# A change to a kernel

A Trainium2 kernel in raw Bass. Each change is traced through the code before it is run; then its result is given, and at the end why.

## The inputs

From the reference program:

~~~python
D_MODEL = 1024
BATCH = 1
SEQ = 512
DEPTH = 1
CHUNK = 64
EPS = 1e-6
MLA_HEADS = 8
MLA_Q_RANK = 384
MLA_KV_RANK = 256
MLA_NOPE = 64
MLA_ROPE = 32
MLA_V = 64
MLA_QK = MLA_NOPE + MLA_ROPE
ROPE_THETA = 10000.0
Q_BLOCK = 128
RWKV_HEADS = 8
RWKV_HEAD = 64
RWKV_DIM = RWKV_HEADS * RWKV_HEAD
W_LORA = 64
A_LORA = 64
G_LORA = 128
LN_X_EPS = 64e-5
MIX_WIDTH = MLA_HEADS * MLA_V + RWKV_DIM
MLA_COLS = MLA_Q_RANK + MLA_KV_RANK + MLA_ROPE
RWKV_COLS = 3 * RWKV_DIM + W_LORA + A_LORA + G_LORA
IN_COLS = MLA_COLS + RWKV_COLS
MLA_SPLITS = (MLA_Q_RANK, MLA_Q_RANK + MLA_KV_RANK)
RWKV_SPLITS = (RWKV_DIM, 2 * RWKV_DIM, 3 * RWKV_DIM, 3 * RWKV_DIM + W_LORA, 3 * RWKV_DIM + W_LORA + A_LORA)
PEER_HEADS = 8
N_KEYS = 128
N_EXPERTS = N_KEYS * N_KEYS
PEER_DQ = 256
PEER_DHALF = PEER_DQ // 2
PEER_TOPK = 16
TOK_BLOCK = 128
CONV_CH = D_MODEL // 2
CONV_K = 31
CONV_GROUPS = 8
POOL_CH = D_MODEL // 2
POOL_WINDOWS = (2, 4, 8, 16)
N_POOL_GROUPS = len(POOL_WINDOWS)
FFN_K = 3
def setup_inputs(seed=0):
    out = dict(first_inputs(seed))
    for name, value in second_inputs(seed + 1).items():
        if name != "x":
            out[name + "_2"] = value
    return out
def setup_inputs(seed=0):
    import zlib
    import numpy as np
    out = dict(_drawn_inputs(seed))
    spreads = {}
    factors = {'g_cq': 2.83,
     'g_qnorm': 2.874,
     'g_knorm': 3.053,
     'g_attn_out': 9.706,
     'w2': 2.963,
     'a0': 2.846,
     'ln_x_w': 14.013,
     'ln_x_b': 13.756,
     'g_ffn': 8.037,
     'b_ada_2': 8.0,
     'b_dw_a_2': 8.0,
     'ln_a_g_2': 200.0,
     'ln_a_b_2': 200.0,
     'pool_scale_2': 164.107,
     'ln1_b_2': 2.854,
     'b_dw_f_2': 27.502,
     'ln2_b_2': 2.831}
    for name, (base, spread) in spreads.items():
        noise = np.random.default_rng([zlib.crc32(name.encode()), seed]).standard_normal(out[name].shape)
        drawn = base * np.exp(spread * noise) if base else spread * noise
        out[name] = __import__('jax').numpy.asarray(drawn.astype(out[name].dtype))
    for name, factor in factors.items():
        out[name] = (out[name] * factor).astype(out[name].dtype)
    return out
~~~

## The kernel

This version passes the check below. Parts that the changes do not touch are left out, as marked.

~~~python
from contextlib import ExitStack
import numpy as np
import concourse.bass as bass
from concourse import mybir
ALU = mybir.AluOpType
ACT = mybir.ActivationFunctionType
F32 = mybir.dt.float32
I32 = mybir.dt.int32
U32 = mybir.dt.uint32
AX = mybir.AxisListType.X
P = 128
S = 512
NT = S // P
D = 1024
KD = D // P
EPS = 1e-6
LN_EPS = 1e-5
H = 8
DQK = 96
DN = 64
DR = 32
HALF = DR // 2
QR = 384
KVR = 256
MLA_COLS = QR + KVR + DR
RD = 512
RM = RD // P
LN_X_EPS = 64e-5
KAPPA = float(np.exp(-0.5))
LEVELS = 7
NK = 128
TOPK = 16
NSEL = H * TOPK
RING = 8
CONV_K = 31
POOL = (2, 4, 8, 16)
D_FF = 2816
NF = D_FF // P
ALPHA = 2.0 ** 0.25
ADA_EARLY = 4
ADD_AT, NORM_AT, TURN_AT, EXP_AT = 2, (6, 10, 14), 24, 112
STEPS = 32
SELECT_AT = [15 + 3 * i for i in range(STEPS)]
GATES_AT = 120
CH = 4096
NWR = 3
JOBS = [
    ("hT", 4, 4), ("pm", 4, 4), ("cT", 3, 2), ("q", 4, 4), ("kv", 4, 4), ("qkT", 12, 8),
    ("att", 40, 64), ("pr", 2, 0), ("lora", 12, 0), ("kn", 0, 4), ("bonus", 0, 1),
    ("tok", 4, 8),
    ("inv0", 28, 48), ("inv1", 28, 48), ("chain", 12, 28),
    ("yT", 8, 4), ("wo", 4, 12), ("pq", 8, 8), ("s", 16, 0), ("ada", 8, 0),
    ("modc", 0, 1), ("acc", 8, 8), ("in2", 24, 4), ("ln", 0, 2), ("pw", 0, 8),
    ("yb", 0, 8), ("wout", 4, 12), ("up", 44, 0), ("down", 4, 4), ("end", 0, 0),
]
FIRST_A, FIRST_D = {}, {}
_a = _d = 0
for _name, _na, _nd in JOBS:
    FIRST_A[_name], FIRST_D[_name] = _a, _d
    _a, _d = _a + _na, _d + _nd
PR_EARLY, PR_IN_ATT = 4, 12
def pr_after(u):
    m = PR_EARLY + (u - 2) // 3
    return m if (u - 2) % 3 == 0 and PR_EARLY <= m < PR_IN_ATT else None
def unit_job(u):
    return FIRST_A["att"] + u + sum(pr_after(v) is not None for v in range(u))
def pr_job(m):
    if m < PR_EARLY:
        return FIRST_A["qkT"] + m
    return FIRST_A["att"] + 4 * (m - PR_EARLY) + 3 if m < PR_IN_ATT else FIRST_A["pr"] + m - PR_IN_ATT
def _cols(items):
    at, n = {}, 0
    for name, w in items:
        at[name] = (n, n + w)
        n += w
    return at, n
CONST, NCONST = _cols([("ident", P), ("ones", P), ("zero", P), ("lowrow", P), ("negrow", P),
                       ("level", LEVELS * P), ("strict", P), ("incl", P), ("heads", P), ("head2", 2),
                       ("invfreq", HALF), ("iota", TOPK), ("cnt", 4 * 16)])
VECS = [("g_mix", 8), ("mu", 14), ("g_cq", 3), ("g_ckv", 2), ("w0", 4), ("a0", 4), ("k_k", 4), ("k_a", 4),
        ("r_k", 4), ("c", 8), ("b_mod", 32), ("w_conv", 4 * CONV_K), ("b_conv", 4), ("ln_a_g", 4),
        ("ln_a_b", 4), ("pool_scale", 8), ("w_ff", 44 * 3), ("b_ff", 44)]
VEC, NVEC = _cols(VECS)
ROW1, NROW1 = _cols([("g_q", DQK), ("g_k", DQK), ("g_attn", RD), ("ln_x_w", RD), ("ln_x_b", RD)])
ROW2, NROW2 = _cols([("b_g1", D), ("b_g2", D), ("ln1_g", D), ("ln1_b", D), ("ln2_g", D), ("ln2_b", D)])
def constants():
    c = np.zeros((P, NCONST), np.float32)
    def put(name, v):
        a, b = CONST[name]
        c[:, a:b] = v
    i, j = np.arange(P)[:, None], np.arange(P)[None, :]
    put("ident", i == j)
    put("ones", 1.0)
    lev = [((j & (1 << l)) > 0) & ((i & (1 << l)) == 0) & ((i >> (l + 1)) == (j >> (l + 1)))
           for l in range(LEVELS)]
    put("level", np.concatenate(lev, 1))
    put("strict", i < j)
    put("incl", i <= j)
    put("heads", (i // 64) == (j // 64))
# ... lines 100 to 107 left out
def build(nc, x, pos, cst, vec, row1, gffn, row2, w_in, w_uq, w_uk, w_uv, lora, w_o, w_pq, keys, uv,
          w_ada, w_in2, w_pw, w_pool, w_out, w_up, w_down, out):
    with ExitStack() as ctx:
        def sb(name, shape, dt=F32):
            return ctx.enter_context(nc.sbuf_tensor(name, shape, dt))
        X = sb("X", [P, NT, D])
        HN = sb("HN", [P, NT, D])
        HT = sb("HT", [P, KD, S])
        WR = sb("WR", [P, NWR, CH])
        AR = sb("AR", [P, 22784])
        C = sb("C", [P, NCONST])
        V = sb("V", [P, NVEC])
        RW = sb("RW", [P, 2048])
        SC = sb("SC", [P, 1240])
        PA = ctx.enter_context(nc.psum_tensor("PA", [P, 4, 512], F32))
        PD = ctx.enter_context(nc.psum_tensor("PD", [P, 4, 512], F32))
        def cc(name):
            return C[:, CONST[name][0]:CONST[name][1]]
        def vv(name, m=None):
            a, b = VEC[name]
            return V[:, a:b] if m is None else V[:, a + m:a + m + 1]
        def r1(name):
            return RW[:, ROW1[name][0]:ROW1[name][1]]
        def ar(a, n, *dims):
            v = AR[:, a:a + n]
            if len(dims) == 1:
                return v.rearrange("p (a b) -> p a b", a=dims[0])
            if len(dims) == 2:
                return v.rearrange("p (a b c) -> p a b c", a=dims[0], b=dims[1])
            return v
        ident = cc("ident")
        LV = cc("level").rearrange("p (l n) -> p l n", l=LEVELS)
        names = ["a_full", "a_free", "d_full", "d_free", "dve", "act",
                 "in_x", "in_const", "in_gffn", "in_row2", "out_done",
                 "xn", "xn2", "xn3", "xn4",
                 "cn", "qk_normed", "smax", "probs", "raw_used", "lora_in", "prt",
                 "kx_sq", "rkk", "rexp", "rhat",
                 "ct", "x1t", "tmid", "ycomb",
                 "topk", "idx", "dots", "geluv", "gates", "gelu", "gated", "diag", "uv_used", "csil",
                 "bufs", "conv", "convsq", "silu_in", "silu", "pooled", "merged",
                 "lnx", "upraw_used", "gelu_in", "ff", "fin", "row2free",
                 "peer_clear", "sscan", "Lm", "ffgelu", "var", "rstd"]
        s = {}
        for nm in names:
            s[nm] = ctx.enter_context(nc.semaphore(nm))
        w_sem = [ctx.enter_context(nc.semaphore(f"w_slot{i}")) for i in range(NWR)]
        uv_full = [ctx.enter_context(nc.semaphore(f"uv_full{i}")) for i in range(RING)]
        n = {nm: 0 for nm in names}
        def tell(ins, name):
            n[name] += 1
            ins.then_inc(s[name], 1)
        QK = ar(0, 6144).rearrange("p (t g d) -> p t g d", t=NT, g=2 * H)
        QKT = ar(6144, 8192, 2 * H)
        VA = ar(14336, 2048, NT)
        CT = ar(16384, 2560, 5)
        PM = ar(18944, 2688, NT)
        PB = ar(18944, 1024, 2)
        PT = ar(19968, 1024, 2)
        RT, KT, VT, LT = (ar(2048 * i, 2048, 4) for i in range(4))
        SG, CS, AT, KK, GT, E1, E2 = (ar(2048 * i, 2048, 4) for i in range(4, 11))
        RAW = ar(16384, 4 * 513, 4)
        VTOK = HT[:, 0:4, :]
        KTOK, BTOK = SG, CS
        MT, CTL, XI, ZI = VT, LT, E1, E2
        def XT(h):
            return HT[:, 4 + h, :] if h < 4 else WR[:, 0, 512 * (h - 4):512 * (h - 4) + 512]
        MATS = [ar(4096, 3072).rearrange("p (m h n) -> p m h n", m=3, h=H),
                ar(18432, 3072).rearrange("p (m h n) -> p m h n", m=3, h=H)]
        FS = [ar(4096 + 3072, 1024, 2), ar(18432 + 3072, 1024, 2)]
        UV = AR[:, 0:RING * 2048].rearrange("p (r n) -> p r n", r=RING)
        QPT = ar(0, 8192, 16)
        SS = [HT[:, 0:4, :].rearrange("p a b -> p (a b)"), HT[:, 4:8, :].rearrange("p a b -> p (a b)"),
              ar(16384, 2048), ar(18432, 2048)]
        CAND = ar(20480, 2048)
        GF = ar(20480, 1024)
        SGA = ar(0, 2048, 4)
        PO = ar(0, 2048, 4)
        YAP = ar(2048, 4 * 542, 4)
        UP = ar(4216, 4 * 528, 4)
        CV = ar(6328, 2048, 4)
        GA = ar(8376, 4096, 8)
        GB = ar(12472, 4096, 8)
        R2 = ar(16600, NROW2)
        MG = HT
        EQ = VT
        SILU = ar(8192, 1024, 8)
        MODROW = ar(9216, 4096)
        FT = ar(0, NF * S, NF)
        HT4 = ar(11264, 4096, 8)
        UR = HN.rearrange("p a b -> p (a b)")[:, 0:4 * 514].rearrange("p (a b) -> p a b", a=4)
        UC = HT[:, 0:4, :]
        sc_at = [0]
        def small(w, dt=F32):
            a = sc_at[0]
            sc_at[0] += w
            assert sc_at[0] <= 1240, sc_at[0]
            v = SC[:, a:a + w]
            return v if dt is F32 else v.bitcast(dt)
# ... lines 206 to 219 left out
        tmid = small(512)
# ... lines 221 to 227 left out
        DG = lvl[:, 0:1024].rearrange("p (r n) -> p r n", r=RING)
        GATE = lvl[:, 1024:1280].rearrange("p (r n) -> p r n", r=2)
        IDX = C[:, CONST["lowrow"][0]:CONST["negrow"][1]].rearrange("p (r n) -> p r n", r=2).bitcast(U32)
        DOT = small(RING)
        GEL = small(RING)
        csil2 = small(8)
        ffst = small(14 * NT)
        chunks = []
        def col_chunk(w, c0, w_cols, chan, job, k=KD):
            chunks.append((k * w_cols, w[:, c0:c0 + w_cols].rearrange("(k p) n -> p k n", p=P), k, chan, job))
        col_chunk(w_in, 0, 512, "a", FIRST_A["pm"] + 3)
# ... lines 239 to 267 left out
        s_down = ctx.enter_context(nc.semaphore("down_chunk"))
        CNUM = {}
        at = 0
# ... lines 271 to 276 left out
        def chunk(pe, number, k=None):
            cols, _, kk, _, _ = chunks[number]
            pe.wait_ge(w_sem[number % NWR], 16 * (number // NWR + 1))
            return WR[:, number % NWR, 0:cols].rearrange("p (k n) -> p k n", k=k or kk)
        block = ctx.enter_context(nc.Block())
        @block.sync
        def _(sp):
# ... lines 284 to 289 left out
            def load(i):
                cols, src, k, _, _ = chunks[i]
                if i >= NWR:
                    _, _, _, chan, job = chunks[i - NWR]
                    if chan == "down":
                        sp.wait_ge(s_down, job + 1)
                    else:
                        sp.wait_ge(s[chan + "_full"], job + 1)
                dst = WR[:, i % NWR, 0:cols]
                if len(src.shape) == 3:
                    dst = dst.rearrange("p (k n) -> p k n", k=k)
                sp.dma_start(dst, src).then_inc(w_sem[i % NWR], 16)
            for i in range(len(chunks)):
                load(i)
                if i == CNUM["pq"]:
                    sp.wait_ge(s["d_free"], FIRST_D["wo"])
                    sp.dma_start(GF, gffn).then_inc(s["in_gffn"], 16)
                if i == CNUM["wout"]:
# ... lines 308 to 314 left out
        def _(pe):
            cnt = {"a": 0, "d": 0}
            def bank(chan):
                j = cnt[chan]
                cnt[chan] += 1
                if j >= 4:
                    pe.wait_ge(s[chan + "_free"], j - 3)
                return (PA if chan == "a" else PD)[:, j % 4, :]
            def full(chan, ins):
                ins.then_inc(s[chan + "_full"], 1)
            def transposes(chan, srcs, rows=P, cols=P):
                b = bank(chan)
                for i, src in enumerate(srcs):
                    ins = nc.tensor.transpose(b[0:cols, rows * i:rows * i + rows], src, ident[0:rows, 0:rows])
                full(chan, ins)
            def product(chan, pairs, w=512, rows=P):
                b = bank(chan)[0:rows, 0:w]
                for i, (lhsT, rhs) in enumerate(pairs):
                    ins = nc.tensor.matmul(b, lhsT, rhs, start=(i == 0), stop=(i == len(pairs) - 1))
                full(chan, ins)
            def turn_block(ready, t, chans):
                pe.wait_ge(s[ready], t + 1)
                for i in range(2):
                    transposes(chans[i], [HN[:, t, P * k:P * k + P] for k in range(4 * i, 4 * i + 4)])
            def turn(ready, count=1):
                for k in range(KD):
                    if k == 0:
                        pe.wait_ge(s[ready], NT * count)
                    transposes("ad"[k % 2], [HN[:, t, P * k:P * k + P] for t in range(NT)])
            pe.wait_ge(s["in_const"], 64)
            turn("xn")
            pe.wait_ge(s["a_free"], FIRST_A["pm"])
            pe.wait_ge(s["d_free"], FIRST_D["pm"])
            w0_, w1_ = chunk(pe, 0), chunk(pe, 1)
            for t in range(NT):
# ... lines 350 to 355 left out
            pe.wait_ge(s["a_free"], FIRST_A["q"])
            pe.wait_ge(s["d_free"], FIRST_D["q"])
            uq = chunk(pe, CNUM["uq"])
            for t in range(NT):
# ... lines 360 to 366 left out
            def projection(m):
                w = chunk(pe, CNUM["pr"] + m // 4)
                product("a", [(w[:, k, P * (m % 4):P * (m % 4) + P], HT[:, k, :]) for k in range(KD)])
# ... lines 370 to 374 left out
            pe.wait_ge(s["a_free"], FIRST_A["att"])
            pe.wait_ge(s["d_free"], FIRST_D["att"])
            units = [(t, h) for t in range(NT) for h in range(H)]
            for u in range(len(units) + 2):
# ... lines 379 to 390 left out
                if u >= 2:
                    t, h = units[u - 2]
                    pe.wait_ge(s["d_free"], FIRST_D["att"] + (1 if u == 2 else 2 * (u - 2)))
                    product("d", [(PT[:, (u - 2) % 2, P * j:P * j + P], VA[:, j, 64 * h:64 * h + 64])
                                  for j in range(t + 1)], 64)
# ... lines 396 to 419 left out
            for t in range(NT):
                transposes("d", [VT[:, m, P * t:P * t + P] for m in range(4)])
            pe.wait_ge(s["rhat"], 4)
            for t in range(NT):
                transposes("a", [KT[:, m, P * t:P * t + P] for m in range(4)])
                transposes("d", [AT[:, m, P * t:P * t + P] for m in range(4)])
            for grp in range(2):
                fa, fd = FIRST_A[f"inv{grp}"], FIRST_D[f"inv{grp}"]
                if grp == 0:
                    pe.wait_ge(s["a_free"], fa)
                    pe.wait_ge(s["d_free"], fd)
                for q in range(4):
                    h = 4 * grp + q
                    o = 64 * (h % 2)
                    b = bank("d")
                    for c in range(NT):
                        sl = slice(P * c, P * c + P)
                        ins = nc.tensor.matmul(b[:, sl], AT[o:o + 64, h // 2, sl], KK[o:o + 64, h // 2, sl],
                                               start=True, stop=True)
                    full("d", ins)
                for q in range(4):
                    pe.wait_ge(s["x1t"], 4 * grp + q + 1)
                    transposes("a", [XT(4 * grp + q)[:, P * c:P * c + P] for c in range(NT)])
                for lev in range(1, LEVELS):
                    last = lev == LEVELS - 1
                    for q in range(4):
                        if lev == 1:
                            pe.wait_ge(s["a_free"], fa + q + 1)
                        else:
                            pe.wait_ge(s["d_free"], fd + 4 + 8 * (lev - 2) + 2 * q + 2)
                        pe.wait_ge(s["ct"], 24 * grp + 4 * (lev - 1) + q + 1)
                        b = bank("a")
                        for c in range(NT):
                            sl = slice(P * c, P * c + P)
                            ins = nc.tensor.matmul(b[:, sl], CTL[:, q, sl], XI[:, q, sl], start=True, stop=True)
                        full("a", ins)
                    for q in range(4):
                        xt = XT(4 * grp + q)
                        pe.wait_ge(s["a_free"], fa + 4 * lev + q + 1)
                        b = bank("d")
                        for c in range(NT):
                            sl = slice(P * c, P * c + P)
                            ins = nc.tensor.matmul(b[:, sl], ZI[:, q, sl], xt[:, sl], start=True, stop=True)
                        full("d", ins)
                        if not last:
                            b = bank("d")
                            for c in range(NT):
                                sl = slice(P * c, P * c + P)
                                ins = nc.tensor.matmul(b[:, sl], xt[:, sl], ZI[:, q, sl], start=True, stop=True)
                            full("d", ins)
            fa, fd = FIRST_A["chain"], FIRST_D["chain"]
            def matrices(c):
                sl = slice(P * c, P * c + P)
                for left, right in ((KT, KK), (KT, RT), (AT, RT)):
                    for odd in range(2):
                        b = bank("d")
                        o = 64 * odd
                        for q in range(4):
                            ins = nc.tensor.matmul(b[:, P * q:P * q + P], left[o:o + 64, q, sl],
                                                   right[o:o + 64, q, sl], start=True, stop=True)
                        full("d", ins)
            matrices(0)
            pe.wait_ge(s["d_free"], fd)
            pe.wait_ge(s["tmid"], 1)
            for c in range(NT):
                sl = slice(P * c, P * c + P)
                mat, f_, sk_ = MATS[c % 2], FS[c % 2][:, 0, :], FS[c % 2][:, 1, :]
                heads = [(h, slice(64 * h, 64 * h + 64)) for h in range(H)]
                pe.wait_ge(s["d_free"], fd + 7 * c + 6)
                b = bank("a")
                for h, hv in heads:
# ... lines 491 to 493 left out
                if c + 1 < NT:
                    matrices(c + 1)
                pe.wait_ge(s["a_free"], fa + 3 * c + 1)
                b = bank("a")
                for h, hv in heads:
                    ins = nc.tensor.matmul(b[:, hv], XT(h)[:, sl], f_[:, hv], start=True, stop=True)
                full("a", ins)
                pe.wait_ge(s["a_free"], fa + 3 * c + 2)
                b = bank("d")
                for pr in range(4):
# ... lines 504 to 514 left out
            def modulation(w):
                product("a", [(SILU[:, k, :], w[:, k, :]) for k in range(KD)])
            pe.wait_ge(s["csil"], 8)
            for i in range(ADA_EARLY):
                modulation(chunk(pe, CNUM["ada_early"] + i))
            pe.wait_ge(s["ycomb"], NT)
            for t in range(NT):
                turn_block("ycomb", t, "ad")
            pe.wait_ge(s["a_free"], FIRST_A["wo"])
            pe.wait_ge(s["d_free"], FIRST_D["wo"])
            w = [chunk(pe, CNUM["wo"] + half) for half in range(2)]
            for t in range(NT):
# ... lines 527 to 531 left out
            pe.wait_ge(s["a_free"], FIRST_A["pq"])
            pe.wait_ge(s["d_free"], FIRST_D["pq"])
            for m in range(16):
                w = chunk(pe, CNUM["pq"] + m // 4)
                product("ad"[m % 2], [(w[:, k, P * (m % 4):P * (m % 4) + P], HT[:, k, :]) for k in range(KD)])
            pe.wait_ge(s["a_free"], FIRST_A["s"])
            pe.wait_ge(s["d_free"], FIRST_D["ada"])
            kw = chunk(pe, CNUM["keys"], 16)
            for t in range(NT):
# ... lines 541 to 571 left out
            pe.wait_ge(s["a_free"], FIRST_A["in2"])
            pe.wait_ge(s["d_free"], FIRST_D["in2"])
            for i in range(7):
                w = chunk(pe, CNUM["in2"] + i)
# ... lines 576 to 598 left out
            pe.wait_ge(s["a_free"], FIRST_A["up"])
            pe.wait_ge(s["d_free"], FIRST_D["up"])
            for i in range(11):
                w = chunk(pe, CNUM["up"] + i)
# ... lines 603 to 605 left out
            def down(w, i, kk, t):
                k = 4 * i + kk
                for half in range(2):
                    ins = nc.tensor.matmul(banks[half][t], FT[:, k, P * t:P * t + P],
                                           w[:, kk, 512 * half:512 * half + 512],
                                           start=(k == 0), stop=(k == NF - 1))
                    if k == NF - 1:
                        full("ad"[half], ins)
# ... lines 614 to 627 left out
        def _(act):
            A = nc.scalar.activation
            def take():
                j = n["a_free"]
                act.wait_ge(s["a_full"], j + 1)
                return PA[:, j % 4, :]
            def link():
                act.wait_ge(s["act"], n["act"])
            def turned(dst, scale=None, bias=None):
                for k in range(0, KD, 2):
                    tell(A(dst[:, k, :], take(), ACT.Identity, scale=scale(k) if scale else 1.0,
                           bias=bias(k) if bias else 0.0), "a_free")
            def turned_block(dst, t, k0, scale=None, bias=None):
                b = take()
                if scale is None:
                    tell(nc.scalar.copy(dst[:, k0:k0 + 4, P * t:P * t + P],
                                        b.rearrange("p (k n) -> p k n", k=4)), "a_free")
                    return
                for i in range(4):
                    k = k0 + i
                    tell(A(dst[:, k, P * t:P * t + P], b[:, P * i:P * i + P], ACT.Identity, scale=scale(k),
                           bias=bias(k)), "a_free" if i == 3 else "act")
            def roots(*tiles):
                for v in tiles:
                    act.wait_ge(s["var"], n["rstd"] + 1)
                    tell(A(v, v, ACT.Sqrt), "rstd")
            def ffv(t):
                return ffst[:, 14 * t + 13:14 * t + 14]
# ... lines 656 to 672 left out
            def raw(m):
                b = take()
                if m == 0:
                    act.wait_ge(s["raw_used"], 1)
                if m >= 4:
                    act.wait_ge(s["raw_used"], m - 2)
                tell(nc.scalar.copy(RAW[:, m % 4, 1:513], b), "a_free")
# ... lines 680 to 685 left out
            for t in range(NT):
                for h in range(H):
# ... lines 688 to 690 left out
                    if u >= 2:
                        act.wait_ge(s["d_full"], FIRST_D["att"] + (1 if u == 2 else 2 * u - 4))
                    tell(A(PB[:, u % 2, 0:nk], b[:, 0:nk], ACT.Exp, bias=nmax[:, u:u + 1], scale=DQK ** -0.5,
                           accum_out=rsum[:, u:u + 1]), "probs")
# ... lines 695 to 713 left out
            act.wait_ge(s["Lm"], 2)
            act.wait_ge(s["d_full"], FIRST_D["tok"])
            tell(A(E1[:, :, :], CS[:, :, :], ACT.Exp, scale=-KAPPA), "rexp")
            tell(A(E2[:, :, :], CS[:, :, :], ACT.Exp, scale=KAPPA), "rexp")
            act.wait_ge(s["Lm"], 3)
            act.wait_ge(s["d_full"], FIRST_D["tok"] + 4)
            tell(A(EQ[:, :, :], SG[:, :, :], ACT.Exp, scale=-KAPPA), "rexp")
            act.wait_ge(s["rexp"], n["rexp"])
            for t in range(NT):
                tell(nc.scalar.copy(KTOK[:, t, :], take()), "a_free")
            for grp in range(2):
                for q in range(4):
                    tell(nc.scalar.copy(XI[:, q, :], take()), "a_free")
                for lev in range(1, LEVELS):
                    for q in range(4):
                        b = take()
                        if lev > 1:
                            act.wait_ge(s["d_full"], FIRST_D[f"inv{grp}"] + 4 + 8 * (lev - 2) + 2 * q + 2)
                        tell(nc.scalar.copy(ZI[:, q, :], b), "a_free")
            for c in range(NT):
                for dst in (FS[c % 2][:, 0, :], FS[c % 2][:, 1, :], HN[:, c, 512:1024]):
                    tell(nc.scalar.copy(dst, take()), "a_free")
# ... lines 736 to 743 left out
            def modulation(i):
                b = take()
                if i // 2 in (2, 5):
                    g = (0 if i < 6 else 1024) + 512 * (i % 2)
                    tell(nc.scalar.copy(RW[:, g:g + 512], b), "a_free")
                else:
                    r = i if i < 4 else i - 2
                    tell(nc.scalar.copy(MODROW[0:1, 512 * r:512 * r + 512], b[0:1, :]), "a_free")
# ... lines 752 to 767 left out
            def gate_exp(t):
                act.wait_ge(s["topk"], t + 1)
                tell(A(GATE[:, t % 2, :], GATE[:, t % 2, :], ACT.Exp), "geluv")
            def turned_both(t):
                for k0 in (0, 4):
                    turned_block(HT, t, k0, lambda k: modc[:, 8 + k:9 + k], lambda k: modc[:, k:k + 1])
# ... lines 774 to 830 left out
        def _(dve):
            tt, ts, stt = nc.vector.tensor_tensor, nc.vector.tensor_scalar, nc.vector.scalar_tensor_tensor
            ttr = nc.vector.tensor_tensor_reduce
            def take():
                j = n["d_free"]
                dve.wait_ge(s["d_full"], j + 1)
                return PD[:, j % 4, :]
            def link(ins=None, name="dve"):
                if ins is not None:
                    tell(ins, name)
                dve.wait_ge(s[name], n[name])
            def rstd(dst, scale, eps):
                w = dst.shape[-1]
                r_, v_ = root[:, 0:w], root[:, 16:16 + w]
                link(ts(v_, dst, scale, eps, ALU.mult, ALU.add))
                tell(nc.vector.tensor_copy(dst, v_), "var")
                dve.wait_ge(s["rstd"], n["var"])
                link(nc.vector.reciprocal(r_, dst))
                link(tt(v_, v_, r_, ALU.mult))
                link(stt(v_, v_, -0.5, r_, ALU.mult, ALU.mult))
                link(stt(dst, v_, 1.5, r_, ALU.add, ALU.mult))
            def turned_block(dst, t, scale=None, bias=None):
                b = take()
                if scale is None:
                    tell(nc.vector.tensor_copy(dst[:, 4:8, P * t:P * t + P],
                                               b.rearrange("p (k n) -> p k n", k=4)), "d_free")
                    return
                for k in range(4, 8):
                    tell(ts(dst[:, k, P * t:P * t + P], b[:, P * (k - 4):P * (k - 4) + P], scale(k), bias(k),
                            ALU.mult, ALU.add), "d_free" if k == 7 else "dve")
            def turned(dst, scale=None, bias=None):
                for k in range(1, KD, 2):
                    b = take()
                    if bias:
                        tell(ts(dst[:, k, :], b, scale(k), bias(k), ALU.mult, ALU.add), "d_free")
                    elif scale:
                        tell(ts(dst[:, k, :], b, scale(k), None, ALU.mult), "d_free")
                    else:
                        tell(nc.vector.tensor_copy(dst[:, k, :], b), "d_free")
            def rms_rows(ready):
                for t in range(NT):
                    link(ttr(HN[:, t, :], X[:, t, :], X[:, t, :], 1.0, 0.0, ALU.mult, ALU.add, st_a[:, t:t + 1]))
                rstd(st_a[:, 0:NT], 1.0 / D, EPS)
                for t in range(NT):
                    tell(ts(HN[:, t, :], X[:, t, :], st_a[:, t:t + 1], None, ALU.mult), ready)
            def rms_row(ready, t, gain):
                link(ttr(HN[:, t, :], X[:, t, :], X[:, t, :], 1.0, 0.0, ALU.mult, ALU.add, st_a[:, t:t + 1]))
                rstd(st_a[:, t:t + 1], 1.0 / D, EPS)
                tell(stt(HN[:, t, :], X[:, t, :], st_a[:, t:t + 1], gain, ALU.mult, ALU.mult), ready)
# ... lines 880 to 882 left out
            TWO_PI = [6.28125, 0.0019350051879882812, 3.0199159819567e-07]
            MAGIC = 12582912.0
# ... lines 885 to 904 left out
                tell(nc.vector.tensor_copy(PM[:, t, 512:672], take()[:, 0:160]), "d_free")
            dve.wait_ge(s["a_free"], FIRST_A["cT"])
            dve.wait_ge(s["d_free"], n["d_free"])
            TMP = HN[:, 0:2, :].rearrange("p a b -> p (a b)")
            dve.wait_ge(s["a_full"], FIRST_A["pm"])
            dve.wait_ge(s["d_full"], FIRST_D["pm"])
            st = st_a[:, 8:16]
            for t in range(NT):
# ... lines 913 to 931 left out
                tell(nc.vector.tensor_copy(VA[:, t, :], take()), "d_free")
# ... lines 933 to 959 left out
                tell(nc.vector.tensor_copy(QKT[0:DQK, g, :], take()[0:DQK, :]), "d_free")
            def mix(m):
                dst = (RT, KT, VT, LT)[m // 4][:, m % 4, :]
                dve.wait_ge(s["a_free"], pr_job(m) + 1)
                raw = RAW[:, m % 4, :]
                link(tt(dst, raw[:, 0:512], raw[:, 1:513], ALU.subtract))
                link(stt(dst, dst, vv("mu", m), raw[:, 1:513], ALU.mult, ALU.add), "raw_used")
                tell(dve.nop(), "prt")
            units = [(t, h) for t in range(NT) for h in range(H)]
            for u in range(len(units) + 2):
                if u < len(units):
                    t, h = units[u]
                    nk = P * (t + 1)
                    dve.wait_ge(s["a_full"], unit_job(u) + 1)
                    b = PA[:, unit_job(u) % 4, 0:nk]
                    link(nc.vector.tensor_reduce(nmax[:, u:u + 1], b, AX, ALU.max))
                    tell(ts(nmax[:, u:u + 1], nmax[:, u:u + 1], -DQK ** -0.5, None, ALU.mult), "smax")
                if 1 <= u <= len(units):
                    t, h = units[u - 1]
                    b = take()
                    if u >= 3:
                        dve.wait_ge(s["d_full"], FIRST_D["att"] + 2 * (u - 3) + 3)
                    tell(nc.vector.tensor_copy(PT[:, (u - 1) % 2, 0:P * (t + 1)], b[:, 0:P * (t + 1)]), "d_free")
                if u >= 2:
# ... lines 984 to 1002 left out
            for m in range(4):
                dve.wait_ge(s["rstd"], n["var"] - 3 + m)
                link(nc.vector.reciprocal(E2[:, m, :], E2[:, m, :]))
                link(tt(KK[:, m, :], KK[:, m, :], E2[:, m, :], ALU.mult))
            dve.wait_ge(s["a_free"], FIRST_A["lora"] + 12)
            omk = st_a[:, 40:44]
            link(ts(omk, vv("k_a"), -1.0, 1.0, ALU.mult, ALU.add))
# ... lines 1010 to 1015 left out
            tell(nc.vector.tensor_copy(bon[:, :], b[:, 0:32]), "d_free")
# ... lines 1017 to 1037 left out
                tell(nc.vector.tensor_copy(VTOK[:, t, :], take()), "d_free")
# ... lines 1039 to 1045 left out
            link(tt(KK[:, :, :], KK[:, :, :], EQ[:, :, :], ALU.mult), "rhat")
            for t in range(NT):
                tell(nc.vector.tensor_copy(BTOK[:, t, :], take()), "d_free")
            def by_chunk(z):
                return z.rearrange("p (c n) -> p c n", c=NT)
            def mask(m_):
                return m_.unsqueeze(1).broadcast_to([P, NT, P])
            for grp in range(2):
                fa = FIRST_A[f"inv{grp}"]
                dve.wait_ge(s["a_free"], fa)
                dve.wait_ge(s["d_free"], n["d_free"])
                if grp == 0:
                    dve.wait_ge(s["rhat"], 4)
                    tell(nc.vector.memset(tmid[:, :], 0.0), "tmid")
                for q in range(4):
                    b = take()
                    tell(tt(by_chunk(MT[:, q, :]), by_chunk(b), mask(cc("strict")), ALU.mult), "d_free")
                dve.wait_ge(s["d_free"], n["d_free"])
                for q in range(4):
                    xt = by_chunk(XT(4 * grp + q))
                    link(tt(xt, by_chunk(MT[:, q, :]), mask(LV[:, 0, :]), ALU.mult))
                    link(tt(xt, xt, mask(ident), ALU.add), "x1t")
                for q in range(4):
                    tell(tt(by_chunk(CTL[:, q, :]), by_chunk(MT[:, q, :]), mask(LV[:, 1, :]), ALU.mult), "ct")
                for lev in range(1, LEVELS):
                    for q in range(4):
                        xt = XT(4 * grp + q)
                        b = take()
                        if lev < LEVELS - 1:
                            dve.wait_ge(s["d_full"], n["d_free"] + 2)
                        tell(tt(xt, xt, b, ALU.add), "d_free")
                        if lev < LEVELS - 1:
                            b = take()
                            tell(tt(XI[:, q, :], XI[:, q, :], b, ALU.add), "d_free")
                            dve.wait_ge(s["a_full"], fa + 4 * lev + q + 1)
                            tell(tt(by_chunk(CTL[:, q, :]), by_chunk(MT[:, q, :]), mask(LV[:, lev + 1, :]),
                                    ALU.mult), "ct")
            def attention_norm(t):
                o3 = HN[:, t, 0:512].rearrange("p (h d) -> p h d", h=H)
                t3 = lvl[:, 0:512].rearrange("p (h d) -> p h d", h=H)
                st = st_a[:, 16:24]
                link(tt(t3, o3, o3, ALU.mult))
                link(nc.vector.tensor_reduce(st, t3, AX, ALU.add))
                rstd(st, 1.0 / 64, EPS)
                link(tt(o3, o3, st.unsqueeze(2).broadcast_to([P, H, 64]), ALU.mult))
                link(tt(HN[:, t, 0:512], HN[:, t, 0:512], r1("g_attn"), ALU.mult))
            def output_norm(t):
                dve.wait_ge(s["a_free"], FIRST_A["chain"] + 3 * t + 3)
                g_ = lvl[:, 0:512]
                h3 = lambda z: z.rearrange("p (h d) -> p h d", h=H)
# ... lines 1096 to 1110 left out
            def matrices(c):
                for m, mk in enumerate(("strict", "incl", "incl")):
                    for odd in range(2):
                        b = take()
                        tell(tt(MATS[c % 2][:, m, odd:H:2, :], by_chunk(b), mask(cc(mk)), ALU.mult),
                             "d_free")
            dve.wait_ge(s["d_free"], n["d_free"])
            matrices(0)
            for c in range(NT):
                if c + 1 < NT:
                    matrices(c + 1)
                b = take()
                dve.wait_ge(s["a_full"], FIRST_A["chain"] + 3 * c + 3)
                for pr in range(4):
                    f2 = slice(P * pr, P * pr + P)
# ... lines 1126 to 1144 left out
            for m in range(1, 16, 2):
                tell(nc.vector.tensor_copy(QPT[:, m, :], take()), "d_free")
            def top_sixteen(part, vals, idx, src, width, first, last):
                for g in range(first, last):
                    sg_ = src[:, width * g:width * g + width]
# ... lines 1150 to 1204 left out
            def gates(t):
                dve.wait_ge(s["geluv"], t + 1)
                g3 = GATE[:, t % 2, :].rearrange("p (h k) -> p h k", h=H)
                link(nc.vector.tensor_reduce(gmx[:, 0:8], g3, AX, ALU.add))
                link(nc.vector.reciprocal(gmx[:, 8:16], gmx[:, 0:8]))
                link(tt(g3, g3, gmx[:, 8:16].unsqueeze(2).broadcast_to([P, H, TOPK]), ALU.mult), "gates")
# ... lines 1211 to 1251 left out
            def added(t):
                for half in range(2):
                    b = take()
                    xs = X[:, t, 512 * half:512 * half + 512]
                    link(tt(xs, xs, b, ALU.add), "d_free")
# ... lines 1257 to 1340 left out
            def r2(name):
                return R2[:, ROW2[name][0]:ROW2[name][1]]
# ... lines 1343 to 1356 left out
            def gated(j):
                dve.wait_ge(s["ffgelu"], j + 1)
                v_ = UC[:, 2 * (j % 2), :]
                link(tt(FT[:, j, :], v_, UC[:, 2 * (j % 2) + 1, :], ALU.mult), "ff")
# ... lines 1361 to 1397 left out
def kernel(**inputs):
# ... lines 1399 to 1402 left out
    def f(name):
        return _np.asarray(inputs[name])
    def cols(v):
        return _np.ascontiguousarray(_np.asarray(v).reshape(-1, P).T)
    def rows(*vs):
        return _np.ascontiguousarray(_np.broadcast_to(_np.concatenate([_np.asarray(v).reshape(-1) for v in vs])[None], (P, sum(_np.asarray(v).size for v in vs))))
# ... lines 1409 to 1417 left out
    lora = _np.concatenate([_np.concatenate([f("w2")[0], f("a2")[0]], 0), f("g2")[0]], 1)
# ... lines 1419 to 1433 left out
    args = [nc.dram_tensor(k, v.shape, _mybir.dt.from_np(v.dtype), kind="ExternalInput").ap()
            for k, v in arrays.items()]
    out = nc.dram_tensor("out_0", (S, D), F32, kind="ExternalOutput").ap()
# ... lines 1437 to 1440 left out
~~~

## The check

Each version is built for the chip and then run in the instruction-level simulator with its race detector on. The run must end, and the outputs must be finite and agree with the reference within bounds. A version can fail by a data race, a semaphore race, a deadlock, NaN or inf, wrong values, a read of memory that it has not written, or a refusal by the build. The simulator fills memory that was never written with NaN and refuses most reads of bytes that still belong to an earlier tile.

## Change 1, to the kernel above

~~~diff
--- before.py
+++ after.py
@@ -48,7 +48,7 @@
     ("hT", 4, 4), ("pm", 4, 4), ("cT", 3, 2), ("q", 4, 4), ("kv", 4, 4), ("qkT", 12, 8),
     ("att", 40, 64), ("pr", 2, 0), ("lora", 12, 0), ("kn", 0, 4), ("bonus", 0, 1),
     ("tok", 4, 8),
-    ("inv0", 28, 48), ("inv1", 28, 48), ("chain", 12, 28),
+    ("inv", 32, 48), ("chain", 12, 28),
     ("yT", 8, 4), ("wo", 4, 12), ("pq", 8, 8), ("s", 16, 0), ("ada", 8, 0),
     ("modc", 0, 1), ("acc", 8, 8), ("in2", 24, 4), ("ln", 0, 2), ("pw", 0, 8),
     ("yb", 0, 8), ("wout", 4, 12), ("up", 44, 0), ("down", 4, 4), ("end", 0, 0),
@@ -92,8 +92,10 @@
     put("ident", i == j)
     put("ones", 1.0)
     lev = [((j & (1 << l)) > 0) & ((i & (1 << l)) == 0) & ((i >> (l + 1)) == (j >> (l + 1)))
-           for l in range(LEVELS)]
-    put("level", np.concatenate(lev, 1))
+           for l in range(LEVELS - 1)]
+    lev += [lev[0].T, i == j]
+    lev = [np.concatenate([m[0:64, 0:64], m[64:128, 64:128]], 0) for m in lev]
+    put("level", np.pad(np.concatenate(lev, 1), ((0, 0), (0, LEVELS * P - 64 * len(lev)))))
     put("strict", i < j)
     put("incl", i <= j)
     put("heads", (i // 64) == (j // 64))
@@ -136,13 +138,14 @@
                 return v.rearrange("p (a b c) -> p a b c", a=dims[0], b=dims[1])
             return v
         ident = cc("ident")
-        LV = cc("level").rearrange("p (l n) -> p l n", l=LEVELS)
+        LV = cc("level").rearrange("p (l n) -> p l n", n=64)
+        LOW0, IDENT2 = LV[:, LEVELS - 1, :], LV[:, LEVELS, :]
         names = ["a_full", "a_free", "d_full", "d_free", "dve", "act",
                  "in_x", "in_const", "in_gffn", "in_row2", "out_done",
                  "xn", "xn2", "xn3", "xn4",
                  "cn", "qk_normed", "smax", "probs", "raw_used", "lora_in", "prt",
                  "kx_sq", "rkk", "rexp", "rhat",
-                 "ct", "x1t", "tmid", "ycomb",
+                 "ct", "x1", "xp", "tmid", "ycomb",
                  "topk", "idx", "dots", "geluv", "gates", "gelu", "gated", "diag", "uv_used", "csil",
                  "bufs", "conv", "convsq", "silu_in", "silu", "pooled", "merged",
                  "lnx", "upraw_used", "gelu_in", "ff", "fin", "row2free",
@@ -169,8 +172,11 @@
         VTOK = HT[:, 0:4, :]
         KTOK, BTOK = SG, CS
         MT, CTL, XI, ZI = VT, LT, E1, E2
+        XP = HT[:, 4:8, :]
+        XTS = WR[:, 0, :].rearrange("p (q c n) -> p q c n", q=4, n=P)
+        UR64 = HN[0:64, :, 512:1024]
         def XT(h):
-            return HT[:, 4 + h, :] if h < 4 else WR[:, 0, 512 * (h - 4):512 * (h - 4) + 512]
+            return WR[:, 0, 512 * h:512 * h + 512]
         MATS = [ar(4096, 3072).rearrange("p (m h n) -> p m h n", m=3, h=H),
                 ar(18432, 3072).rearrange("p (m h n) -> p m h n", m=3, h=H)]
         FS = [ar(4096 + 3072, 1024, 2), ar(18432 + 3072, 1024, 2)]
@@ -423,50 +429,47 @@
             for t in range(NT):
                 transposes("a", [KT[:, m, P * t:P * t + P] for m in range(4)])
                 transposes("d", [AT[:, m, P * t:P * t + P] for m in range(4)])
-            for grp in range(2):
-                fa, fd = FIRST_A[f"inv{grp}"], FIRST_D[f"inv{grp}"]
-                if grp == 0:
-                    pe.wait_ge(s["a_free"], fa)
-                    pe.wait_ge(s["d_free"], fd)
+            fa, fd = FIRST_A["inv"], FIRST_D["inv"]
+            pe.wait_ge(s["a_free"], fa)
+            pe.wait_ge(s["d_free"], fd)
+            def half_blocks(chan, pairs, upper=False):
+                b = bank(chan)
+                for i in range(8):
+                    for o in ((0,) if upper else (0, 64)):
+                        lhsT, rhs, at = pairs(i, o)
+                        ins = nc.tensor.matmul(b[at:at + 64, 64 * i:64 * i + 64], lhsT, rhs, start=True, stop=True)
+                full(chan, ins)
+            def token_block(z, q, i, o):
+                hd, tok = 64 * (i // 4), P * (i % 4) + o
+                return z[hd:hd + 64, q, tok:tok + 64]
+            def block(z, q, i, o):
+                return z[o:o + 64, q, 64 * i:64 * i + 64]
+            for q in range(4):
+                half_blocks("a", lambda i, o: (token_block(AT, q, i, o), token_block(KK, q, i, o), o))
+                half_blocks("d", lambda i, o: (token_block(KK, q, i, o), token_block(AT, q, i, o), o))
+            for q in range(4):
+                half_blocks("a", lambda i, o: (token_block(AT, q, i, 0), token_block(KK, q, i, 64), 0), True)
+            for lev in range(1, LEVELS - 1):
+                top = lev == LEVELS - 2
                 for q in range(4):
-                    h = 4 * grp + q
-                    o = 64 * (h % 2)
-                    b = bank("d")
-                    for c in range(NT):
-                        sl = slice(P * c, P * c + P)
-                        ins = nc.tensor.matmul(b[:, sl], AT[o:o + 64, h // 2, sl], KK[o:o + 64, h // 2, sl],
-                                               start=True, stop=True)
-                    full("d", ins)
+                    if lev == 1:
+                        pe.wait_ge(s["x1"], q + 1)
+                    else:
+                        pe.wait_ge(s["d_free"], fd + 4 + 8 * (lev - 2) + 2 * q + 2)
+                    pe.wait_ge(s["ct"], 4 * (lev - 1) + q + 1)
+                    half_blocks("a", lambda i, o: (block(CTL, q, i, o), block(XI, q, i, o), o))
                 for q in range(4):
-                    pe.wait_ge(s["x1t"], 4 * grp + q + 1)
-                    transposes("a", [XT(4 * grp + q)[:, P * c:P * c + P] for c in range(NT)])
-                for lev in range(1, LEVELS):
-                    last = lev == LEVELS - 1
-                    for q in range(4):
-                        if lev == 1:
-                            pe.wait_ge(s["a_free"], fa + q + 1)
-                        else:
-                            pe.wait_ge(s["d_free"], fd + 4 + 8 * (lev - 2) + 2 * q + 2)
-                        pe.wait_ge(s["ct"], 24 * grp + 4 * (lev - 1) + q + 1)
-                        b = bank("a")
-                        for c in range(NT):
-                            sl = slice(P * c, P * c + P)
-                            ins = nc.tensor.matmul(b[:, sl], CTL[:, q, sl], XI[:, q, sl], start=True, stop=True)
-                        full("a", ins)
-                    for q in range(4):
-                        xt = XT(4 * grp + q)
-                        pe.wait_ge(s["a_free"], fa + 4 * lev + q + 1)
-                        b = bank("d")
-                        for c in range(NT):
-                            sl = slice(P * c, P * c + P)
-                            ins = nc.tensor.matmul(b[:, sl], ZI[:, q, sl], xt[:, sl], start=True, stop=True)
-                        full("d", ins)
-                        if not last:
-                            b = bank("d")
-                            for c in range(NT):
-                                sl = slice(P * c, P * c + P)
-                                ins = nc.tensor.matmul(b[:, sl], xt[:, sl], ZI[:, q, sl], start=True, stop=True)
-                            full("d", ins)
+                    if lev == 1:
+                        pe.wait_ge(s["xp"], q + 1)
+                    pe.wait_ge(s["a_free"], fa + 8 + 4 * (lev - 1) + q + 1)
+                    half_blocks("d", lambda i, o: (block(ZI, q, i, o), block(XP, q, i, o), o))
+                    half_blocks("d", lambda i, o: (block(XP, q, i, o), block(ZI, q, i, o), o), top)
+            for q in range(4):
+                pe.wait_ge(s["d_free"], fd + 4 + 8 * (LEVELS - 3) + 2 * q + 2)
+                half_blocks("a", lambda i, o: (UR64[:, q, 64 * i:64 * i + 64], block(XI, q, i, 0), 64), True)
+            for q in range(4):
+                pe.wait_ge(s["a_free"], fa + 8 + 4 * (LEVELS - 2) + q + 1)
+                half_blocks("d", lambda i, o: (block(ZI, q, i, 64), XTS[64:128, q, i, 64:128], 0), True)
             fa, fd = FIRST_A["chain"], FIRST_D["chain"]
             def matrices(c):
                 sl = slice(P * c, P * c + P)
@@ -480,7 +483,7 @@
                         full("d", ins)
             matrices(0)
             pe.wait_ge(s["d_free"], fd)
-            pe.wait_ge(s["tmid"], 1)
+            pe.wait_ge(s["tmid"], 2)
             for c in range(NT):
                 sl = slice(P * c, P * c + P)
                 mat, f_, sk_ = MATS[c % 2], FS[c % 2][:, 0, :], FS[c % 2][:, 1, :]
@@ -721,15 +724,17 @@
             act.wait_ge(s["rexp"], n["rexp"])
             for t in range(NT):
                 tell(nc.scalar.copy(KTOK[:, t, :], take()), "a_free")
-            for grp in range(2):
+            for q in range(4):
+                tell(nc.scalar.copy(MT[:, q, :], take()), "a_free")
+            for q in range(4):
+                tell(nc.scalar.copy(UR64[:, q, :], take()[0:64, :]), "a_free")
+            for lev in range(1, LEVELS):
+                rows = slice(0, P) if lev < LEVELS - 1 else slice(64, P)
                 for q in range(4):
-                    tell(nc.scalar.copy(XI[:, q, :], take()), "a_free")
-                for lev in range(1, LEVELS):
-                    for q in range(4):
-                        b = take()
-                        if lev > 1:
-                            act.wait_ge(s["d_full"], FIRST_D[f"inv{grp}"] + 4 + 8 * (lev - 2) + 2 * q + 2)
-                        tell(nc.scalar.copy(ZI[:, q, :], b), "a_free")
+                    b = take()
+                    if lev > 1:
+                        act.wait_ge(s["d_full"], FIRST_D["inv"] + 4 + 8 * (lev - 2) + 2 * q + 2)
+                    tell(nc.scalar.copy(ZI[rows, q, :], b[rows, :]), "a_free")
             for c in range(NT):
                 for dst in (FS[c % 2][:, 0, :], FS[c % 2][:, 1, :], HN[:, c, 512:1024]):
                     tell(nc.scalar.copy(dst, take()), "a_free")
@@ -1046,40 +1051,52 @@
             link(tt(KK[:, :, :], KK[:, :, :], EQ[:, :, :], ALU.mult), "rhat")
             for t in range(NT):
                 tell(nc.vector.tensor_copy(BTOK[:, t, :], take()), "d_free")
+            fa, fd = FIRST_A["inv"], FIRST_D["inv"]
+            def blocks(z):
+                return z.rearrange("p (c n) -> p c n", c=8)
+            def mask64(m_):
+                return m_.unsqueeze(1).broadcast_to([P, 8, 64])
+            dve.wait_ge(s["d_free"], n["d_free"])
+            dve.wait_ge(s["rhat"], 4)
+            dve.wait_ge(s["a_free"], FIRST_A["lora"] + 12)
+            tell(nc.vector.memset(XTS[64:128, :, :, 0:64], 0.0), "tmid")
+            tell(nc.vector.memset(tmid[:, :], 0.0), "tmid")
+            for q in range(4):
+                b = take()
+                link(tt(blocks(XI[:, q, :]), blocks(b), mask64(LOW0), ALU.mult), "d_free")
+                tell(tt(blocks(XI[:, q, :]), blocks(XI[:, q, :]), mask64(IDENT2), ALU.add), "x1")
+            for q in range(4):
+                dve.wait_ge(s["a_free"], fa + q + 1)
+                tell(tt(blocks(CTL[:, q, :]), blocks(MT[:, q, :]), mask64(LV[:, 1, :]), ALU.mult), "ct")
+                link(tt(blocks(XP[:, q, :]), blocks(MT[:, q, :]), mask64(LV[:, 0, :]), ALU.mult))
+                link(tt(blocks(XP[:, q, :]), blocks(XP[:, q, :]), mask64(IDENT2), ALU.add), "xp")
+            for lev in range(1, LEVELS - 1):
+                top = lev == LEVELS - 2
+                for q in range(4):
+                    b = take()
+                    if top:
+                        dve.wait_ge(s["d_full"], n["d_free"] + 2)
+                        for o in (0, 64):
+                            rows = slice(o, o + 64)
+                            tell(tt(XTS[rows, q, :, rows], blocks(XP[rows, q, :]), blocks(b[rows, :]), ALU.add),
+                                 "dve" if o == 0 else "d_free")
+                        b = take()
+                        tell(tt(XI[0:64, q, :], XI[0:64, q, :], b[0:64, :], ALU.add), "d_free")
+                        dve.wait_ge(s["dve"], n["dve"])
+                    else:
+                        dve.wait_ge(s["d_full"], n["d_free"] + 2)
+                        tell(tt(XP[:, q, :], XP[:, q, :], b, ALU.add), "d_free")
+                        b = take()
+                        tell(tt(XI[:, q, :], XI[:, q, :], b, ALU.add), "d_free")
+                        dve.wait_ge(s["a_full"], fa + 8 + 4 * (lev - 1) + q + 1)
+                        tell(tt(blocks(CTL[:, q, :]), blocks(MT[:, q, :]), mask64(LV[:, lev + 1, :]), ALU.mult), "ct")
+            for q in range(4):
+                b = take()
+                tell(nc.vector.tensor_copy(XTS[0:64, q, :, 64:128], blocks(b[0:64, :])), "d_free")
             def by_chunk(z):
                 return z.rearrange("p (c n) -> p c n", c=NT)
             def mask(m_):
                 return m_.unsqueeze(1).broadcast_to([P, NT, P])
-            for grp in range(2):
-                fa = FIRST_A[f"inv{grp}"]
-                dve.wait_ge(s["a_free"], fa)
-                dve.wait_ge(s["d_free"], n["d_free"])
-                if grp == 0:
-                    dve.wait_ge(s["rhat"], 4)
-                    tell(nc.vector.memset(tmid[:, :], 0.0), "tmid")
-                for q in range(4):
-                    b = take()
-                    tell(tt(by_chunk(MT[:, q, :]), by_chunk(b), mask(cc("strict")), ALU.mult), "d_free")
-                dve.wait_ge(s["d_free"], n["d_free"])
-                for q in range(4):
-                    xt = by_chunk(XT(4 * grp + q))
-                    link(tt(xt, by_chunk(MT[:, q, :]), mask(LV[:, 0, :]), ALU.mult))
-                    link(tt(xt, xt, mask(ident), ALU.add), "x1t")
-                for q in range(4):
-                    tell(tt(by_chunk(CTL[:, q, :]), by_chunk(MT[:, q, :]), mask(LV[:, 1, :]), ALU.mult), "ct")
-                for lev in range(1, LEVELS):
-                    for q in range(4):
-                        xt = XT(4 * grp + q)
-                        b = take()
-                        if lev < LEVELS - 1:
-                            dve.wait_ge(s["d_full"], n["d_free"] + 2)
-                        tell(tt(xt, xt, b, ALU.add), "d_free")
-                        if lev < LEVELS - 1:
-                            b = take()
-                            tell(tt(XI[:, q, :], XI[:, q, :], b, ALU.add), "d_free")
-                            dve.wait_ge(s["a_full"], fa + 4 * lev + q + 1)
-                            tell(tt(by_chunk(CTL[:, q, :]), by_chunk(MT[:, q, :]), mask(LV[:, lev + 1, :]),
-                                    ALU.mult), "ct")
             def attention_norm(t):
                 o3 = HN[:, t, 0:512].rearrange("p (h d) -> p h d", h=H)
                 t3 = lvl[:, 0:512].rearrange("p (h d) -> p h d", h=H)
~~~

### Trace

1. Hunks in order.
- JOBS: `inv0`/`inv1` (56 a, 96 d) become `inv` (32 a, 48 d).
- `constants`: six level masks, `lev[0].T` and the identity, folded to 64 columns each.
- Views and semaphores: `LV`, `LOW0`, `IDENT2`; `x1t` becomes `x1` and `xp`.
- Buffers: `XP` = `HT[:, 4:8, :]`, `XTS` in `WR` slot 0, `UR64` in `HN[0:64, :, 512:1024]`; `XT(h)` lies wholly in slot 0.
- PE: `half_blocks` replaces both groups, with a 64-wide inverse and an off-diagonal step; `tmid` wait 1 becomes 2.
- ACT: copies to `MT`, `UR64`, `ZI`.
- DVE: new masks, `XI`, `XP`, `CTL`, `XTS` code.

2. Do the job counts match on both sides? PE a: 4 + 4 + 5·4 + 4 = 32. ACT takes 4 + 4 + 6·4 = 32. PE d: 4 + 5·8 + 4 = 48. DVE takes 4 + 5·4·2 + 4 = 48. The removed totals 56 − 32 = 24 and 96 − 48 = 48 are multiples of 4, so bank rotation is unchanged.

3. Are the constants in range? Eight masks of 64 columns are 512; the pad is 896 − 512 = 384. `LV` has 14 slices. `LOW0` is slice 6 = `lev[0].T`, `IDENT2` slice 7 = identity. `LV[:, lev + 1, :]` reaches 5 at lev 4, the last real level. The fold puts the first diagonal half on partitions 0-63 and the second on 64-127, which is how the products are laid out.

4. Is the algebra right? Bank a gives ATᵀ·KK per 64-token diagonal block, upper after masking; bank d gives KKᵀ·AT, masked by `LOW0`, plus identity: X at level 0. `XP` is its transpose. ZI = CTLᵀ·XI = C·X; XP += ZIᵀ·XP and XI += XPᵀ·ZI are the old recurrences. Off-diagonal: UR64ᵀ·XI[0:64] = C·X0 into rows 64-127; then ZIᵀ·XTS[64:128, …, 64:128] = (X1·C·X0)ᵀ into the upper right. The lower left is the memset zero. Column i = 4·odd + c with 128 columns each gives 1024q + 512·odd + 128c, which is `XT(2q + odd)` at chunk c. The full 128 inverse is rebuilt.

5. First trips. PE waits `a_free` ≥ fa and `d_free` ≥ fd, and `rhat` ≥ 4 stands earlier. `MT` is `VT`/`EQ`: could ACT overwrite `EQ` while DVE reads it? ACT needs `a_full` fa+1, which PE reaches only after DVE's `BTOK` copies, and those follow `link(..., "rhat")`, a completion wait. Ordered.

6. DVE start. `XI` is `E1`, whose rhat reads DVE has already finished. `CTL` and `XP` wait `a_free` ≥ fa+q+1, so `MT` is written. `XP` takes `HT` 4-7, whose projection reads lie before fa. The two XI steps are joined by `link(..., "d_free")`; the two XP steps by `link`. The Trainium skill's Vector engine page warns that consecutive operations do not make a read-after-write safe; each pair here has a semaphore.

7. Slot 0 of `WR`: is a weight chunk still read at the memset of `XTS`? DVE waits `a_free` ≥ FIRST_A["lora"] + 12, and tok, kn and bonus show no chunk read. The chunk list is left out, so its slot numbers cannot be formed; the old group-1 `XT` already owned slot 0 until the chain, and the last chain read of `XT` is unmoved.

8. Middle trip, lev 2, q = 1. PE waits `d_free` ≥ fd + 4 + 0 + 2 + 2 = fd+8 (lev 1, q 1, both jobs) and `ct` ≥ 6: four initial, two from lev 1. Its a job is fa+13, and the d pair waits `a_free` ≥ fa+14. ACT writes `ZI` after `d_full` ≥ fd+8, so the old ZI reads are done. DVE takes fd+14, waits two full jobs before changing `XP`, then waits `a_full` ≥ fa+14 before rewriting `CTL`. Every reuse has its wait.

9. Last level, lev 5. `ct` needs 16 + q + 1 and DVE's lev 4 gives 17 to 20. The second product writes rows 0-63 only and DVE reads `b[0:64, :]` only. `XTS` gets two adds; the first tells `dve`, the second `d_free`. Could the bank be reused before the first add reads it? The Trainium skill's PSUM page calls VectorE's queue strict FIFO, and the `dve.wait_ge(s["dve"], n["dve"])` follows within the same q. The next user of that bank is fd+40+2q; for q=0 it needs `d_free` ≥ fd+37. That threshold is the second add's own increment, behind the first in the FIFO.

10. Off-diagonal step. PE waits `d_free` ≥ fd + 36 + 2q + 2. `UR64` was copied before `a_free` fa+8, already passed. ACT at lev 6 copies only rows 64-127, which the matmul wrote, after `d_full` ≥ fd+36+2q+2. The final product waits `a_free` ≥ fa+28+q+1. DVE copies only `b[0:64, :]`. No unwritten half is read.

11. Chain. `d_free` ≥ chain's fd covers all `XTS` writes; the half told on `dve` precedes them by the DVE wait. `tmid` ≥ 2 covers both memsets. `MATS[0]` overlies `MT`/`CTL`, `MATS[1]` overlies `XI`/`ZI`; DVE writes them only after `d_full` of chain jobs, behind PE's last reads. ACT's `HN[:, c, 512:1024]` overwrites `UR64` after chain `a_full`.

12. Deadlock? At lev 1 the third d pair is fd+8 and needs `d_free` ≥ fd+5, which DVE's q=0 work supplies while needing only fd+4, fd+5 full and an earlier `a_full`. ACT's waits name jobs PE issued before. No cycle.

13. Operands. Each lhsT/rhs pair shares a 64-partition base (hd, o, 0, or 64) and each output starts at 0 or 64. GpSimd touches none of it. The inner `block` function is local to the PE function.

14. Row tiles: the first jobs write one bank from hd = 0 for i < 4 and hd = 64 for i ≥ 4, on the same output partitions. The Trainium skill's PSUM page says two TensorE writes from different row tiles into one bank and quadrant raise a collision when simultaneous. No semaphore separates i=3 from i=4. The bytes are disjoint and on one queue; the skill says MATMULs start and complete in program order, yet also that row tiles run concurrently. This is a possible chip hazard; whether the simulator models it is not shown.

15. Forecast: counts, algebra and waits all close. The riskiest ordinary access is the early `XTS` write into `WR` slot 0, closed by `dve.wait_ge(s["a_free"], FIRST_A["lora"] + 12)`. The row-tile writes of step 14 are the remaining doubt, as a bank conflict. A pass is the likelier result.

Verdict before the run: it passes the check (chance of passing: 75 in 100).

### Result

The version failed with a data race.

~~~text
PsumBankConflict: PSUM bank conflict (core 0): PE WRITE(PA) and the earlier PE WRITE(PA) both use PSUM bank 1, partitions 0-31, and nothing orders them: the earlier instruction is PE instruction #643 and engine PE is only synchronized with PE instructions through #636. PSUM collision: two Tensor Engine matmuls from different row tiles (stationary operands at SBUF partitions 0 and 64, tiling mode 64x64) write the same PSUM bank quadrant (partitions 0-63 and 0-63) without ordering. The PE array runs different row tiles of one tiling mode concurrently; on trn2 this is NRT error 1004 (PSUM_COLLISION) at 4 or more fp32 columns per matmul and silently wrong sums at 1-2 columns.
Prior Instruction I-1117 :  PE Matmult out=[dt.float32@PA_set+704:[[2048, 64], [1, 64]]] in=[dt.float32@AR_set+14720:[[22784, 64], [1, 64]], dt.float32@AR_set+12672:[[22784, 64], [1, 64]]] start_tensor_calc=True stop_tensor_calc=True tile_size=(64, 64) tile_position=(0, 0) 
Current Instruction I-1119 :  PE Matmult out=[dt.float32@PA_set+768:[[2048, 64], [1, 64]]] in=[dt.float32@AR_set+1472512:[[22784, 64], [1, 64]], dt.float32@AR_set+1470464:[[22784, 64], [1, 64]]] start_tensor_calc=True stop_tensor_calc=True tile_size=(64, 64) tile_position=(64, 0) 
~~~

## Trying a fix

Step 14 found this: PA bank 1 is job fa = 89, q = 0; columns 192 and 256 are i = 3 and i = 4, at row tiles 0 and 64. Each bank needs one `hd`, including the bank d and upper jobs; regrouping heads supplies this without waits.

~~~diff
--- before.py
+++ after.py
@@ -177,5 +177,6 @@
         UR64 = HN[0:64, :, 512:1024]
         def XT(h):
-            return WR[:, 0, 512 * h:512 * h + 512]
+            a = 512 * (4 * (h // 4) + 2 * (h % 2) + (h // 2) % 2)
+            return WR[:, 0, a:a + 512]
         MATS = [ar(4096, 3072).rearrange("p (m h n) -> p m h n", m=3, h=H),
                 ar(18432, 3072).rearrange("p (m h n) -> p m h n", m=3, h=H)]
@@ -441,6 +442,6 @@
                 full(chan, ins)
             def token_block(z, q, i, o):
-                hd, tok = 64 * (i // 4), P * (i % 4) + o
-                return z[hd:hd + 64, q, tok:tok + 64]
+                hd, pair, tok = 64 * (q % 2), 2 * (q // 2) + i // 4, P * (i % 4) + o
+                return z[hd:hd + 64, pair, tok:tok + 64]
             def block(z, q, i, o):
                 return z[o:o + 64, q, 64 * i:64 * i + 64]
~~~

Each `token_block` job now has one row tile. Head 2·pair + q%2 lands in slot 2q + i//4, and `XT` maps heads 0 to 7 onto slots 0, 2, 1, 3, 4, 6, 5, 7. Counts and waits stay. Later `block` products put different row tiles in different quadrants. The risks are a left-out reader that assumes the old slot order and a hidden race over `WR` slot 0; both seem small. Chance of passing: 85 in 100.

The patched version passed the check.

The pass confirms that one `hd` per bank removes the conflict and that `XT` finds the regrouped heads; the patched version was not run on a chip. It cures the fault, adds no order, and gives up nothing of the change. "Each bank needs one `hd`" is too strong: a completion wait between the two row tiles would also order them. The d-bank and upper jobs are mended by the same lines but were not tested alone.

## Why change 1 failed

The deciding rule is in the message and on the Trainium skill's PSUM page: TensorE writes from different row tiles of one tiling mode must not meet in one bank quadrant, even at disjoint columns. A chip would be harmed too, since each matmul here has 64 fp32 columns. The old kernel was protected by `o = 64 * (h % 2)`, fixed within each bank.

The trace in hindsight. Step 14 found the fault, yet left it as "a possible chip hazard; whether the simulator models it is not shown", and step 15 forecast a pass. Disjoint bytes, one queue and in-order starts and completions were weighed as if they might order the writes. The PSUM page works by bank and quadrant, not by byte, and measures this case. The TensorE page shows row tiles about 4 ns apart, overlapping for most of their length. The result files a PSUM bank conflict under data race, which the check's list names as a failure. Counting one bank's writers for q=0 (eight on each row tile, four of them on each output half, no wait between the tiles) would have shown that nothing orders the two tiles.

Step 9 also leans on a strict FIFO queue for completion of the first `XTS` add. The patched version keeps these lines, so the check found no fault in them.

To carry over. When a change packs several small matmuls into one PSUM bank, list for each the start partition of its stationary operand and its output quadrants. Two different row tiles of one tiling mode that write one bank quadrant with no completion wait between them can collide, even with disjoint columns and one queue.
